# A change to a kernel

A Trainium2 kernel in Tile. Each change is traced through the code before it is run; then its result is given, and at the end why.

## The inputs

From the reference program:

~~~python
D_MODEL = 1024
BATCH = 1
SEQ = 1024
DEPTH = 1
GDN_HEADS = 4
GDN_HEAD_DIM = 128
GDN_WIDTH = GDN_HEADS * GDN_HEAD_DIM
GDN_CONV = 4
GDN_CHUNK = 64
DIL_HEADS = 8
DIL_HEAD_DIM = 64
DIL_WIDTH = DIL_HEADS * DIL_HEAD_DIM
DIL_PATTERNS = ((128, 1), (512, 4), (2048, 16))
BAND_BLOCK = 128
MIX_WIDTH = GDN_WIDTH + DIL_WIDTH
IN_COLS = 3 * GDN_WIDTH + GDN_WIDTH + 2 * GDN_HEADS + 3 * DIL_WIDTH
D_FF = 2816
FFN_CONV = 3
EPS = 1e-6
kernel_name = "hymba_gdn_dilated_convffn"
_drawn_inputs = setup_inputs
def setup_inputs(seed: int = 0) -> dict:
    key = jax.random.key(seed)
    ks = jax.random.split(key, 14)
    f32 = jnp.float32
    x = jax.random.normal(ks[0], (BATCH, SEQ, D_MODEL), f32)
    norm1_w = 1.0 + 0.02 * jax.random.normal(ks[1], (DEPTH, D_MODEL), f32)
    w_in = jax.random.normal(ks[2], (DEPTH, D_MODEL, IN_COLS), f32) * D_MODEL ** -0.5
    conv_qkv_w = jax.random.normal(ks[3], (DEPTH, GDN_CONV, 3 * GDN_WIDTH), f32) * GDN_CONV ** -0.5
    a_log = jnp.log(jax.random.uniform(ks[4], (DEPTH, GDN_HEADS), f32, 1.0, 16.0))
    dt = jnp.exp(jax.random.uniform(ks[5], (DEPTH, GDN_HEADS), f32, math.log(1e-3), math.log(1e-1)))
    dt_bias = dt + jnp.log(-jnp.expm1(-dt))
    gdn_norm_w = 1.0 + 0.02 * jax.random.normal(ks[6], (DEPTH, GDN_HEAD_DIM), f32)
    w_out = jax.random.normal(ks[7], (DEPTH, MIX_WIDTH, D_MODEL), f32) * MIX_WIDTH ** -0.5
    norm2_w = 1.0 + 0.02 * jax.random.normal(ks[8], (DEPTH, D_MODEL), f32)
    w_up = jax.random.normal(ks[9], (DEPTH, D_MODEL, 2 * D_FF), f32) * D_MODEL ** -0.5
    ffn_conv_w = jax.random.normal(ks[10], (DEPTH, FFN_CONV, 2 * D_FF), f32) * FFN_CONV ** -0.5
    w_down = jax.random.normal(ks[11], (DEPTH, D_FF, D_MODEL), f32) * D_FF ** -0.5
    final_norm_w = 1.0 + 0.02 * jax.random.normal(ks[12], (D_MODEL,), f32)
    return {"x": x, "norm1_w": norm1_w, "w_in": w_in, "conv_qkv_w": conv_qkv_w,
            "a_log": a_log, "dt_bias": dt_bias, "gdn_norm_w": gdn_norm_w, "w_out": w_out,
            "norm2_w": norm2_w, "w_up": w_up, "ffn_conv_w": ffn_conv_w, "w_down": w_down,
            "final_norm_w": final_norm_w}
def setup_inputs(seed=0):
    import zlib
    import numpy as np
    out = dict(_drawn_inputs(seed))
    spreads = {}
    factors = {'norm1_w': 3.633, 'gdn_norm_w': 6.476, 'norm2_w': 12.03, 'final_norm_w': 8.342}
    for name, (base, spread) in spreads.items():
        noise = np.random.default_rng([zlib.crc32(name.encode()), seed]).standard_normal(out[name].shape)
        drawn = base * np.exp(spread * noise) if base else spread * noise
        out[name] = __import__('jax').numpy.asarray(drawn.astype(out[name].dtype))
    for name, factor in factors.items():
        out[name] = (out[name] * factor).astype(out[name].dtype)
    return out
~~~

## The kernel

This version passes the check below.

~~~python
import numpy as np
from contextlib import ExitStack
import concourse.bass as bass
import concourse.tile as tile
from concourse import mybir
F32 = mybir.dt.float32
F32R = mybir.dt.float32r
AF = mybir.ActivationFunctionType
OP = mybir.AluOpType
AX = mybir.AxisListType
PSUM = bass.MemoryType.PSUM
DRAM = bass.MemoryType.DRAM
P = 128
S = 1024
KT = 8
H = 4
NCH = 8
FT = 22
DOWN_GROUP = 2
NEG = -1.0e30
EPS = 1e-6
NA = 19
def hybrid_layer(tc, I, out):
    nc = tc.nc
    es = ExitStack()
    cp = es.enter_context(tc.tile_pool(name="cp", bufs=1))
    xp = es.enter_context(tc.tile_pool(name="xp", bufs=1))
    wp = es.enter_context(tc.tile_pool(name="wp", bufs=1))
    ap_ = es.enter_context(tc.tile_pool(name="ap", bufs=1))
    dp = es.enter_context(tc.tile_pool(name="dp", bufs=1, space=DRAM))
    def A(name, dt=F32, shape=(P, 1024)):
        return ap_.tile(list(shape), dt, name=name, tag="A", bufs=NA)
    def X(name):
        return xp.tile([P, 1024], F32R, name=name, tag="X", bufs=16)
    def const(name, shape, src=None):
        t = cp.tile(list(shape), F32, name=name)
        if src is not None:
            nc.sync.dma_start(t, src)
        return t
    def split(src, hi, lo):
        nc.scalar.activation(hi, src, AF.Copy)
        nc.vector.tensor_tensor(lo, src, hi.bitcast(F32), op=OP.subtract)
    def mm3(dst, lhs, rhs, first, last):
        nc.tensor.matmul(dst, lhs[0], rhs[0], start=first, stop=False)
        nc.tensor.matmul(dst, lhs[0], rhs[1], start=False, stop=False)
        nc.tensor.matmul(dst, lhs[1], rhs[0], start=False, stop=last)
    def weight(src):
        st = wp.tile([P, 1024], F32, name="wst", tag="wst", bufs=2)
        nc.sync.dma_start(st, src)
        hi = wp.tile([P, 1024], F32R, name="whi", tag="whi", bufs=2)
        lo = wp.tile([P, 1024], F32R, name="wlo", tag="wlo", bufs=2)
        split(st, hi, lo)
        return hi, lo
    n1 = const("n1", [P, KT], I["n1"])
    ident = const("ident", [P, P], I["ident"])
    mhalf = const("mhalf", [P, NCH])
    nc.vector.memset(mhalf, -0.5)
    phalf = const("phalf", [P, NCH])
    nc.vector.memset(phalf, 0.5)
    def rsqrt(dst, src, n):
        nc.gpsimd.tensor_tensor(dst, src, mhalf[:, :n], op=OP.pow)
    mixer = dp.tile([8, P, S], F32, name="mixer")
    mdram = dp.tile([H, 32, 1024], F32, name="mdram")
    xdram = dp.tile([H, 32, 1024], F32, name="xdram")
    ab = ExitStack()
    sp = ab.enter_context(tc.tile_pool(name="sp", bufs=1))
    hfp = ab.enter_context(tc.tile_pool(name="hfp", bufs=3, space=PSUM))
    dnp = ab.enter_context(tc.tile_pool(name="dnp", bufs=5, space=PSUM))
    def hf(name="hf"):
        return hfp.tile([P, 512], F32, name=name, tag="hf")
    def dn(name="dn"):
        return dnp.tile([P, 512], F32, name=name, tag="dn")
    xs = []
    acc = A("acc")
    wk0 = []
    for k in range(KT):
        if k % 2 == 0:
            wst = wp.tile([P, 2, 384], F32, name="wst", tag="wst", bufs=2)
            nc.sync.dma_start(wst, I["w0"][k // 2])
        xt = A("xt")
        nc.sync.dma_start(xt, I["xT"][k * P:(k + 1) * P, :])
        if k % 2 == 0:
            whi = wp.tile([P, 2, 384], F32R, name="whi", tag="whi", bufs=2)
            wlo = wp.tile([P, 2, 384], F32R, name="wlo", tag="wlo", bufs=2)
            split(wst, whi, wlo)
            wk0.append((whi, wlo))
        hi = X("xhi")
        lo = X("xlo")
        nc.scalar.activation(hi, xt, AF.Copy, scale=n1[:, k:k + 1])
        nc.vector.scalar_tensor_tensor(lo, xt, n1[:, k:k + 1], hi.bitcast(F32), op0=OP.mult, op1=OP.subtract)
        xs.append((hi, lo))
        sq = A("sq")
        nc.scalar.activation(sq, xt, AF.Square)
        if k == 0:
            sq0 = sq
        elif k == 1:
            nc.gpsimd.tensor_tensor(acc, sq0, sq, op=OP.add)
        else:
            nc.gpsimd.tensor_tensor(acc, acc, sq, op=OP.add)
    ones = const("ones", [P, 8])
    nc.vector.memset(ones, 1.0)
    tri = const("tri", [P, P], I["tri"])
    gcw = const("gcw", [P, 12, 4], I["gcw"])
    gnw = const("gnw", [P, 1], I["gnw"])
    alog = const("alog", [P, H], bass.AP(tensor=I["a_log"].tensor, offset=I["a_log"].offset, ap=[[0, P], [1, H]]))
    dtb = const("dtb", [P, H], bass.AP(tensor=I["dt_bias"].tensor, offset=I["dt_bias"].offset, ap=[[0, P], [1, H]]))
    mk = sp.tile([P, 1888], F32, name="mk")
    nc.sync.dma_start(mk, I["mk"])
    gw2 = const("gw2", [P, 1])
    nc.vector.tensor_scalar(gw2, gnw, 0.5, None, op0=OP.mult)
    pst = [hf() for _ in range(3)] + [dn() for _ in range(3)]
    for k in range(KT):
        w = wk0[k // 2]
        for m in range(3):
            for h in range(2):
                sl = slice(h * 512, h * 512 + 512)
                wm = [t[:, k % 2, m * P:(m + 1) * P] for t in w]
                mm3(pst[2 * m + h], wm, [t[:, sl] for t in xs[k]], k == 0, k == KT - 1)
    ssp = dn()
    for c in range(NCH):
        nc.tensor.matmul(ssp[:, c:c + 1], acc[:, c * P:(c + 1) * P], ones[:, :1], start=True, stop=True)
    rst = const("rst", [P, NCH])
    nc.vector.tensor_scalar(rst, ssp[:, :NCH], 1.0 / 1024, EPS, op0=OP.mult, op1=OP.add)
    rsqrt(rst, rst, NCH)
    rstdB = const("rstdB", [P, S])
    for h in range(2):
        pb = dn()
        for c in range(4):
            i = 4 * h + c
            nc.tensor.transpose(pb[:, c * P:(c + 1) * P], rst[:, i:i + 1].to_broadcast([P, P]), ident)
        nc.vector.tensor_copy(rstdB[:, h * 512:h * 512 + 512], pb)
    def scaled(pair, name, by_class=False):
        t = A(name)
        for h in range(2):
            sl = slice(h * 512, h * 512 + 512)
            if by_class:
                nc.vector.tensor_tensor(t[:, sl].rearrange("p (n c u) -> p n u c", n=4, c=4),
                                        pair[h].rearrange("p (n u c) -> p n u c", n=4, c=4),
                                        rstdB[:, sl].rearrange("p (n u c) -> p n u c", n=4, c=4), op=OP.mult)
            else:
                nc.vector.tensor_tensor(t[:, sl], pair[h], rstdB[:, sl], op=OP.mult)
        return t
    def dense(widx):
        w = weight(I["wi"][widx])
        w = [t.rearrange("p (k m) -> p k m", k=KT) for t in w]
        pr = []
        for h in range(2):
            sl = slice(h * 512, h * 512 + 512)
            pt = hf()
            for k in range(KT):
                mm3(pt, [t[:, k, :] for t in w], [t[:, sl] for t in xs[k]], k == 0, k == KT - 1)
            pr.append(pt)
        return pr
    def conv_silu2(pair, j, name):
        xr = scaled(pair, "xr")
        y = A(name)
        nc.scalar.activation(y, xr, AF.Copy, scale=gcw[:, j, 3:4])
        for d in (1, 2, 3):
            nc.vector.scalar_tensor_tensor(y[:, d:], xr[:, :S - d], gcw[:, j, 3 - d:4 - d], y[:, d:],
                                           op0=OP.mult, op1=OP.add)
        nc.scalar.activation(xr, y, AF.Tanh, scale=0.5)
        nc.vector.scalar_tensor_tensor(y, xr, 1.0, y, op0=OP.add, op1=OP.mult)
        return y
    def silu2(pair, name):
        xr = scaled(pair, "xr")
        y = A(name)
        nc.scalar.activation(y, xr, AF.Tanh, scale=0.5)
        nc.vector.scalar_tensor_tensor(y, y, 1.0, xr, op0=OP.add, op1=OP.mult)
        return y
    def gdn_inputs(prs, h):
        return (conv_silu2(prs[0], 4 + h, "kT"), conv_silu2(prs[1], h, "qT"),
                conv_silu2(prs[2], 8 + h, "vT"), silu2(prs[3], "zz"))
    g0 = gdn_inputs([pst[0:2], pst[2:4], pst[4:6], dense(0)], 0)
    wst = sp.tile([P, KT, 8], F32, name="wba")
    nc.sync.dma_start(wst, I["wba"])
    wb2 = sp.tile([P, KT, 16], F32R, name="wb2")
    split(wst, wb2[:, :, :8], wb2[:, :, 8:])
    barow = A("barow")
    for h in range(2):
        sl = slice(h * 512, h * 512 + 512)
        pt = dn()
        for k in range(KT):
            for i in range(2):
                nc.tensor.matmul(pt[:16], wb2[:, k, :], xs[k][i][:, sl], start=k == 0 and i == 0,
                                 stop=k == KT - 1 and i == 1)
        nc.vector.tensor_tensor(barow[:16, sl], pt[:16], rstdB[:16, sl], op=OP.mult)
    pt = dn()
    for c in range(NCH):
        nc.tensor.transpose(pt[:, c * 16:(c + 1) * 16], barow[:16, c * P:(c + 1) * P], ident[:16, :16])
    bat = sp.tile([P, NCH, 16], F32, name="bat")
    nc.vector.tensor_copy(bat, pt[:, :128].rearrange("p (c j) -> p c j", c=NCH))
    ba = sp.tile([P, NCH, 8], F32, name="ba")
    nc.vector.tensor_tensor(ba, bat[:, :, :8], bat[:, :, 8:], op=OP.add)
    beta = sp.tile([P, NCH, H], F32, name="beta")
    nc.scalar.activation(beta, ba[:, :, :H], AF.Exp, scale=-1.0)
    nc.vector.tensor_scalar(beta, beta, 1.0, None, op0=OP.add)
    nc.vector.reciprocal(beta, beta)
    zt = sp.tile([P, NCH, H], F32, name="zt")
    nc.vector.tensor_tensor(zt, ba[:, :, H:], dtb[:, None, :].to_broadcast([P, NCH, H]), op=OP.add)
    az = sp.tile([P, NCH, H], F32, name="az")
    nc.scalar.activation(az, zt, AF.Abs)
    nc.scalar.activation(az, az, AF.Exp, scale=-1.0)
    nc.scalar.activation(az, az, AF.Ln, bias=1.0)
    nc.vector.scalar_tensor_tensor(az, zt, 0.0, az, op0=OP.max, op1=OP.add)
    ea = sp.tile([P, H], F32, name="ea")
    nc.scalar.activation(ea, alog, AF.Exp)
    g = sp.tile([P, NCH, H], F32, name="g")
    nc.vector.scalar_tensor_tensor(g, az, -1.0, ea[:, None, :].to_broadcast([P, NCH, H]), op0=OP.mult, op1=OP.mult)
    pt = dn()
    nc.tensor.matmul(pt[:, :NCH * H], tri, g.rearrange("p c h -> p (c h)"), start=True, stop=True)
    gc = sp.tile([P, NCH, H], F32, name="gc")
    nc.vector.tensor_copy(gc, pt[:, :NCH * H].rearrange("p (c h) -> p c h", c=NCH))
    def v8(t):
        return t.rearrange("p (c t) -> p c t", c=NCH)
    def small(name, n=NCH):
        return sp.tile([P, n], F32, name=name, tag=name, bufs=2)
    def gdn(h, kT, qT, vT, zz):
        dec = A("dec")
        gamB = A("gamB")
        gend = small("gend")
        for hh in range(2):
            c0 = 4 * hh
            sl = slice(hh * 512, hh * 512 + 512)
            pg = dn()
            for c in range(4):
                nc.tensor.transpose(pg[:, c * P:(c + 1) * P], gc[:, c0 + c, h:h + 1].to_broadcast([P, P]), ident)
            pv = pg.rearrange("p (c t) -> p c t", c=4)
            gcb = gc[:, c0:c0 + 4, h:h + 1]
            nc.vector.tensor_tensor(v8(dec)[:, c0:c0 + 4, :], pv, gcb.to_broadcast([P, 4, P]), op=OP.subtract)
            nc.vector.tensor_tensor(gend[:, c0:c0 + 4], pv[:, :, P - 1], gc[:, c0:c0 + 4, h], op=OP.subtract)
            nc.scalar.activation(gamB[:, sl], pg, AF.Exp)
        nc.gpsimd.affine_select(v8(dec), v8(dec), pattern=[[0, NCH], [1, P]], compare_op=OP.is_ge, fill=NEG,
                                base=0, channel_multiplier=-1)
        nc.scalar.activation(dec, dec, AF.Exp)
        eg = small("eg")
        nc.scalar.activation(eg, gend, AF.Exp)
        ge = small("ge")
        nc.vector.tensor_copy(ge, v8(gamB)[:, :, P - 1])
        ktok = A("ktok")
        vtok = A("vtok")
        sqk = A("sqk")
        sqq = A("sqq")
        for hh in range(2):
            sl = slice(hh * 512, hh * 512 + 512)
            for src, dst, fn in ((kT, ktok, AF.Copy), (qT, sqq, AF.Square), (vT, vtok, AF.Copy)):
                pt = dn()
                for c in range(4):
                    i = 4 * hh + c
                    nc.tensor.transpose(pt[:, c * P:(c + 1) * P], src[:, i * P:(i + 1) * P], ident)
                nc.scalar.activation(dst[:, sl], pt, fn)
        nc.gpsimd.tensor_tensor(sqk, ktok, ktok, op=OP.mult)
        ssk = small("ssk")
        ssq = small("ssq")
        nc.vector.tensor_reduce(ssk, v8(sqk), axis=AX.X, op=OP.add)
        nc.vector.tensor_reduce(ssq, v8(sqq), axis=AX.X, op=OP.add)
        nc.vector.tensor_scalar(ssk, ssk, 4.0 * EPS, None, op0=OP.add)
        nc.vector.tensor_scalar(ssq, ssq, 128.0, 512.0 * EPS, op0=OP.mult, op1=OP.add)
        rq = small("rq")
        rsqrt(rq, ssq, NCH)
        nk = small("nk")
        nc.gpsimd.tensor_tensor(nk, ssk, phalf, op=OP.pow)
        nc.vector.tensor_scalar(nk, nk, 0.5, None, op0=OP.mult)
        bp = small("bp")
        nc.vector.reciprocal(bp, ssk)
        nc.vector.tensor_tensor(bp, bp, beta[:, :, h], op=OP.mult)
        ke = small("ke")
        nc.vector.tensor_tensor(ke, bp, eg, op=OP.mult)
        ua = [A("ua", shape=(P, 4, 2, P)) for _ in range(2)]
        for c in range(NCH):
            cs = slice(c * P, (c + 1) * P)
            pt = dn()
            nc.tensor.matmul(pt[:, :P], kT[:, cs], kT[:, cs], start=True, stop=True)
            nc.tensor.matmul(pt[:, P:2 * P], kT[:, cs], qT[:, cs], start=True, stop=True)
            nc.vector.scalar_tensor_tensor(ua[c // 4][:, c % 4], pt[:, :2 * P].rearrange("p (a t) -> p a t", a=2),
                                           bp[:, c:c + 1], dec[:, None, cs].to_broadcast([P, 2, P]),
                                           op0=OP.mult, op1=OP.mult)
        def U(c, rows, cols):
            return ua[c // 4][rows, c % 4, 0, cols]
        nc.gpsimd.tensor_tensor(v8(vtok), v8(vtok), nk[:, :, None].to_broadcast([P, NCH, P]), op=OP.mult)
        nc.gpsimd.tensor_tensor(v8(ktok), v8(ktok), ke[:, :, None].to_broadcast([P, NCH, P]), op=OP.mult)
        nc.gpsimd.tensor_tensor(kT, kT, gamB, op=OP.mult)
        nc.gpsimd.tensor_tensor(qT, qT, gamB, op=OP.mult)
        md = mdram[h].rearrange("(c r) (j i) -> r j c i", r=4, j=32)
        for r in range(4):
            b = slice(32 * r, 32 * r + 32)
            for q in range(2):
                nc.sync.dma_start(md[r][:, 4 * q:4 * q + 4, :], ua[q][b, :, 0, b])
        mt = A("mt")
        nc.sync.dma_start(mt[:32], mdram[h])
        mt = mt[:32].rearrange("p (j i) -> p j i", j=32)
        xi_t = A("xi")
        xi = xi_t[:32].rearrange("p (i c) -> p i c", i=32)
        tmp_t = sp.tile([P, 256], F32, name="tmp", tag="tmp", bufs=2)
        tmp = tmp_t[:32]
        nc.gpsimd.memset(xi, 0.0)
        nc.gpsimd.affine_select(xi, xi, pattern=[[1, 32], [-1, 32]], compare_op=OP.not_equal, fill=1.0, base=0,
                                channel_multiplier=0)
        for j in range(31):
            ni, ncol = 31 - j, j + 1
            tv = tmp[:, :ni * ncol].rearrange("p (i c) -> p i c", i=ni)
            nc.vector.tensor_tensor(tv, mt[:, j, j + 1:, None].to_broadcast([32, ni, ncol]),
                                    xi[:, j, None, :ncol].to_broadcast([32, ni, ncol]), op=OP.mult)
            nc.vector.tensor_tensor(xi[:, j + 1:, :ncol], xi[:, j + 1:, :ncol], tv, op=OP.subtract)
        nc.sync.dma_start(xdram[h], xi_t[:32])
        x64 = sp.tile([P, NCH, 64], F32, name="x64")
        nc.gpsimd.memset(x64, 0.0)
        xd = xdram[h].rearrange("(c r) (i j) -> r i c j", r=4, i=32)
        for r in range(4):
            nc.sync.dma_start(x64[32 * r:32 * r + 32, :, 32 * (r % 2):32 * (r % 2) + 32], xd[r])
        yt = A("yt", shape=(P, NCH, P))
        nc.gpsimd.memset(yt, 0.0)
        for r in range(4):
            b = slice(32 * r, 32 * r + 32)
            o = 32 * (r % 2)
            nc.vector.transpose(yt[b, :, b], x64[b, :, o:o + 32])
        w1p = dn()
        w1v = w1p[:, :256].rearrange("p (c j) -> p c j", c=NCH)
        w1 = sp.tile([P, NCH, 32], F32, name="w1")
        for p in range(2):
            a, b = slice(64 * p, 64 * p + 32), slice(64 * p + 32, 64 * p + 64)
            for c in range(NCH):
                nc.tensor.matmul(w1v[b, c, :], U(c, a, b), x64[a, c, 0:32], start=True, stop=True)
            nc.scalar.activation(w1[b], w1v[b], AF.Copy)
        y1p = dn()
        y1v = y1p[:, :256].rearrange("p (c j) -> p c j", c=NCH)
        for p in range(2):
            a, b = slice(64 * p, 64 * p + 32), slice(64 * p + 32, 64 * p + 64)
            for c in range(NCH):
                nc.tensor.matmul(y1v[a, c, :], w1[b, c, :], yt[b, c, b], start=True, stop=True)
                if p == 0:
                    nc.tensor.matmul(y1v[b, c, :], yt[b, c, b], w1[b, c, :], start=True, stop=True)
            nc.scalar.activation(yt[a, :, b], y1v[a], AF.Copy, scale=-1.0)
        nc.scalar.activation(x64[32:64, :, 0:32], y1v[32:64], AF.Copy, scale=-1.0)
        lo, up = slice(0, 64), slice(64, 128)
        w2p = dn()
        w2v = w2p.rearrange("p (c j) -> p c j", c=NCH)
        for c in range(NCH):
            nc.tensor.matmul(w2v[up, c, :], U(c, lo, up), x64[lo, c, :], start=True, stop=True)
        w2 = sp.tile([P, NCH, 64], F32, name="w2")
        nc.scalar.activation(w2[up], w2v[up], AF.Copy)
        y2p = dn()
        y2v = y2p.rearrange("p (c j) -> p c j", c=NCH)
        for c in range(NCH):
            nc.tensor.matmul(y2v[lo, c, :], w2[up, c, :], yt[up, c, up], start=True, stop=True)
        nc.scalar.activation(yt[lo, :, up], y2v[lo], AF.Copy, scale=-1.0)
        osb = A("osb")
        st = None
        for c in range(NCH):
            cs = slice(c * P, (c + 1) * P)
            pt = dn()
            if c == 0:
                r = vtok[:, cs]
            else:
                nc.tensor.matmul(pt[:, 0:P], kT[:, cs], st, start=True, stop=True)
                r = sp.tile([P, P], F32, name="r", tag="r", bufs=2)
                nc.vector.tensor_tensor(r, vtok[:, cs], pt[:, 0:P], op=OP.subtract)
            nc.tensor.matmul(pt[:, P:2 * P], yt[:, c, :], r, start=True, stop=True)
            w = sp.tile([P, P], F32, name="w", tag="w", bufs=2)
            nc.vector.tensor_copy(w, pt[:, P:2 * P])
            if c < NCH - 1:
                nc.tensor.matmul(pt[:, 2 * P:3 * P], ktok[:, cs], w, start=True, stop=True)
                sn = sp.tile([P, P], F32, name="sn", tag="sn", bufs=3)
                if c == 0:
                    nc.vector.tensor_copy(sn, pt[:, 2 * P:3 * P])
                else:
                    nc.vector.scalar_tensor_tensor(sn, st, ge[:, c:c + 1], pt[:, 2 * P:3 * P],
                                                   op0=OP.mult, op1=OP.add)
            if c:
                nc.tensor.matmul(pt[:, 3 * P:], qT[:, cs], st, start=True, stop=False)
            nc.tensor.matmul(pt[:, 3 * P:], ua[c // 4][:, c % 4, 1, :], w, start=not c, stop=True)
            nc.scalar.activation(osb[:, cs], pt[:, 3 * P:], AF.Copy, scale=rq[:, c:c + 1])
            if c < NCH - 1:
                st = sn
        osq = A("osq")
        nc.gpsimd.tensor_tensor(osq, osb, osb, op=OP.mult)
        ms = small("ms")
        nc.vector.tensor_reduce(ms, v8(osq), axis=AX.X, op=OP.add)
        nc.vector.tensor_scalar(ms, ms, 1.0 / 128, EPS, op0=OP.mult, op1=OP.add)
        rsqrt(ms, ms, NCH)
        nc.gpsimd.tensor_tensor(v8(osb), v8(osb), ms[:, :, None].to_broadcast([P, NCH, P]), op=OP.mult)
        oT = A("oT")
        for hh in range(2):
            sl = slice(hh * 512, hh * 512 + 512)
            pt = dn()
            for c in range(4):
                i = 4 * hh + c
                nc.tensor.transpose(pt[:, c * P:(c + 1) * P], osb[:, i * P:(i + 1) * P], ident)
            nc.vector.scalar_tensor_tensor(oT[:, sl], pt, gw2, zz[:, sl], op0=OP.mult, op1=OP.mult)
        nc.sync.dma_start(mixer[h], oT)
    def att(pi, qT, kT, vT):
        vn = A("vn")
        vc = A("vc")
        for hh in range(2):
            sl = slice(hh * 512, hh * 512 + 512)
            for dst, fn in ((vn, lambda i: vT[:, i * P:(i + 1) * P]),
                            (vc, lambda i: vT[:, (i // 2) + 512 * (i % 2):(i // 2) + 512 * (i % 2) + 509:4])):
                pt = dn()
                for c in range(4):
                    nc.tensor.transpose(pt[:, c * P:(c + 1) * P], fn(4 * hh + c), ident)
                nc.scalar.activation(dst[:, sl], pt, AF.Copy)
        oT = A("oT")
        mx = sp.tile([P, NCH, 2], F32, name="mx", tag="mx", bufs=2)
        den = sp.tile([P, NCH, 2], F32, name="den", tag="den", bufs=2)
        for hh in range(2):
            po = dn("po")
            nb = 1 + hh
            pb = [A("pb", shape=(P, 4, nb, P)) if hh else
                  sp.tile([P, 4, nb, P], F32, name="pa", tag="pa", bufs=2) for _ in range(2)]
            for u in range(4):
                n = 4 * hh + u
                for e in range(2):
                    er = slice(64 * e, 64 * e + 64)
                    ps = dn()
                    qv = qT[er, n * P:(n + 1) * P]
                    k0 = max(n - 1, 0) * P
                    n1_ = (n + 1) * P - k0
                    nc.tensor.matmul(ps[:, :n1_], qv, kT[er, k0:k0 + n1_], start=True, stop=True)
                    n2_ = P * nb
                    for c in range(4):
                        nc.tensor.matmul(ps[32 * c:32 * c + 32, n1_:n1_ + n2_], qv[:, 32 * c:32 * c + 32],
                                         kT[er, c:c + 4 * (n2_ - 1) + 1:4], start=True, stop=True,
                                         tile_position=(64 * e, 32 * c))
                    wd = n1_ + n2_
                    sm = sp.tile([P, 512], F32, name="sm", tag="sm", bufs=3)
                    if n == 0:
                        mv = bass.AP(tensor=mk.tensor, offset=mk.offset + 128, ap=[mk.ap[0], [352, 2], [1, 128]])
                        vs = lambda t: t[:, :256].rearrange("p (a b) -> p a b", a=2)
                    elif n < 4:
                        mv = mk[:, 736 + 384 * (n - 1):736 + 384 * n]
                        vs = lambda t: t[:, :384]
                    else:
                        mv = bass.AP(tensor=mk.tensor, offset=mk.offset, ap=[mk.ap[0], [480 - 32 * n, 2], [1, 256]])
                        vs = lambda t: t.rearrange("p (a b) -> p a b", a=2)
                    nc.vector.tensor_tensor_reduce(out=vs(sm), in0=vs(ps), in1=mv, scale=1.0, scalar=NEG, op0=OP.add,
                                                   op1=OP.max, accum_out=mx[:, n, e:e + 1])
                    nm = sp.tile([P, 1], F32, name="nm", tag="nm", bufs=4)
                    nc.vector.tensor_scalar(nm, mx[:, n, e:e + 1], -0.125, None, op0=OP.mult)
                    nc.scalar.activation(sm[:, :wd], sm[:, :wd], AF.Exp, bias=nm, scale=0.125,
                                         accum_out=den[:, n, e:e + 1])
                    pp = dn()
                    for i in range(wd // P):
                        nc.tensor.transpose(pp[:, i * P:(i + 1) * P], sm[:, i * P:(i + 1) * P], ident)
                    pt = sp.tile([P, 256], F32, name="pt", tag="pt", bufs=3)
                    nc.vector.tensor_copy(pt[:, :n1_], pp[:, :n1_])
                    nc.scalar.activation(pb[e][:, u].rearrange("p b t -> p (b t)"), pp[:, n1_:wd], AF.Copy)
                    for i in range(n1_ // P):
                        nc.tensor.matmul(po[er, u * P:(u + 1) * P], v8(vn)[:, k0 // P + i, er], pt[:, i * P:(i + 1) * P],
                                         start=u == 0 and i == 0, stop=False, skip_group_check=True)
            vcv = vc.rearrange("p (c b d) -> p c b d", c=4, b=2)
            for c in range(4):
                for b in range(nb):
                    for e in range(2):
                        er = slice(64 * e, 64 * e + 64)
                        nc.tensor.matmul(po[er].rearrange("p (u t) -> p u t", u=4)[:, :, 32 * c:32 * c + 32],
                                         vcv[:, c, b, er], pb[e][:, :, b, 32 * c:32 * c + 32],
                                         start=False, stop=c == 3 and b == nb - 1, skip_group_check=True)
            rd = sp.tile([P, 4, 2], F32, name="rd", tag="rd", bufs=2)
            nc.vector.reciprocal(rd, den[:, 4 * hh:4 * hh + 4, :])
            pr = dn()
            rb = sp.tile([P, 512], F32, name="rb", tag="rb", bufs=1)
            nc.vector.tensor_copy(rb.rearrange("p (a d) -> p a d", a=8),
                                  rd.rearrange("p u e -> p (u e)")[:, :, None].to_broadcast([P, 8, 64]))
            for u in range(4):
                nc.tensor.transpose(pr[:, u * P:(u + 1) * P], rb[:, u * P:(u + 1) * P], ident)
            nc.scalar.activation(rb, pr, AF.Copy)
            nc.vector.tensor_tensor(
                oT[:, hh * 512:hh * 512 + 512].rearrange("p (n u c) -> p n c u", n=4, c=4),
                po.rearrange("p (n c u) -> p n c u", n=4, c=4),
                rb.rearrange("p (n c u) -> p n c u", n=4, c=4), op=OP.mult)
        nc.sync.dma_start(mixer[4 + pi], oT)
    for s in range(H):
        ai = [scaled(dense(7 * s + 1 + i), nm, i == 0) for i, nm in ((0, "aq"), (1, "ak"), (2, "av"))]
        gdn(s, *g0)
        att(s, *ai)
        if s < H - 1:
            g0 = gdn_inputs([dense(7 * s + 4 + i) for i in range(4)], s + 1)
    first = [0, 1, 2, 4, 5, 6]
    second = [3, 7]
    ots = {}
    def mixer_split(i):
        t = A("ot")
        nc.sync.dma_start(t, mixer[i])
        hi, lo = X("ohi"), X("olo")
        split(t, hi, lo)
        ots[i] = (hi, lo)
    x1 = []
    def out_proj(m, ks, name, off):
        n = len(ks)
        st = wp.tile([P, n, P], F32, name="wst", tag="wst", bufs=2)
        nc.sync.dma_start(st, I["wo"][m, :, off:off + n, :])
        w = [wp.tile([P, n, P], F32R, name=nm, tag=nm, bufs=2) for nm in ("whi", "wlo")]
        split(st, *w)
        for h in range(2):
            sl = slice(h * 512, h * 512 + 512)
            pt = hf()
            for i, k in enumerate(ks):
                mm3(pt, [t[:, i, :] for t in w], [t[:, sl] for t in ots[k]], i == 0, i == n - 1)
            nc.vector.tensor_tensor(x1[m][:, sl], x1[m][:, sl], pt, op=OP.add)
    for i in first:
        mixer_split(i)
    for m in range(8):
        t = A("x1")
        nc.sync.dma_start(t, I["xT"][m * P:(m + 1) * P, :])
        x1.append(t)
        out_proj(m, first, "a", 0)
    for i in second:
        mixer_split(i)
    n2 = const("n2", [P, KT], I["n2"])
    fcw = const("fcw", [P, 2 * FT, 3], I["fcw"])
    fw = const("fw", [P, KT], I["fw"])
    for m in range(8):
        out_proj(m, second, "b", 6)
    ab.close()
    fp = es.enter_context(tc.tile_pool(name="fp", bufs=1))
    upp = es.enter_context(tc.tile_pool(name="upp", bufs=4, space=PSUM))
    dwp = es.enter_context(tc.tile_pool(name="dwp", bufs=4, space=PSUM))
    def up_ps():
        return upp.tile([P, 512], F32, name="up", tag="up")
    def dw_ps():
        return dwp.tile([P, 512], F32, name="dw", tag="dw")
    hs = []
    for m in range(8):
        hi, lo = X("hhi"), X("hlo")
        nc.scalar.activation(hi, x1[m], AF.Copy, scale=n2[:, m:m + 1])
        nc.vector.scalar_tensor_tensor(lo, x1[m], n2[:, m:m + 1], hi.bitcast(F32), op0=OP.mult, op1=OP.subtract)
        hs.append((hi, lo))
    def row_rms(half, accs, dst):
        sl = slice(half * 512, half * 512 + 512)
        pt = dw_ps()
        for c in range(4):
            nc.tensor.matmul(pt[:, c:c + 1], accs[:, half * 512 + c * P:half * 512 + (c + 1) * P], ones[:, :1],
                             start=True, stop=True)
        rs = cp.tile([P, 4], F32, name="rs", tag="rs", bufs=2)
        nc.vector.tensor_scalar(rs, pt[:, :4], 1.0 / 1024, EPS, op0=OP.mult, op1=OP.add)
        rsqrt(rs, rs, 4)
        pb = dw_ps()
        for c in range(4):
            nc.tensor.transpose(pb[:, c * P:(c + 1) * P], rs[:, c:c + 1].to_broadcast([P, P]), ident)
        nc.vector.tensor_copy(dst[:, sl], pb)
    acc2 = fp.tile([P, S], F32, name="acc2", tag="y", bufs=4)
    for m in range(8):
        if m == 0:
            nc.scalar.activation(acc2, x1[m], AF.Square)
        else:
            sq = fp.tile([P, S], F32, name="sq2", tag="y", bufs=4)
            nc.scalar.activation(sq, x1[m], AF.Square)
            nc.gpsimd.tensor_tensor(acc2, acc2, sq, op=OP.add)
    rstd2 = A("rstd2")
    for half in range(2):
        row_rms(half, acc2, rstd2)
    W = {}
    def load(n):
        for gu in range(2):
            W[n, gu] = [t.rearrange("p (k m) -> p k m", k=KT) for t in weight(I["wu"][n, gu])]
        st = wp.tile([P, 1024], F32, name="wst", tag="wst", bufs=2)
        nc.sync.dma_start(st, I["wd"][n * P:(n + 1) * P, :])
        hi = fp.tile([P, 1024], F32R, name="dhi", tag="d", bufs=4)
        lo = fp.tile([P, 1024], F32R, name="dlo", tag="d", bufs=4)
        split(st, hi, lo)
        W[n, 2] = (hi, lo)
    act = {}
    def up(n):
        ys = []
        for gu in range(2):
            w = W.pop((n, gu))
            xr = fp.tile([P, S], F32, name="xr", tag="y", bufs=4)
            for h in range(2):
                sl = slice(h * 512, h * 512 + 512)
                pu = up_ps()
                for k in range(KT):
                    mm3(pu, [t[:, k, :] for t in w], [t[:, sl] for t in hs[k]], k == 0, k == KT - 1)
                nc.vector.tensor_tensor(xr[:, sl], pu, rstd2[:, sl], op=OP.mult)
            j = gu * FT + n
            y = fp.tile([P, S], F32, name="y", tag="y", bufs=4)
            nc.scalar.activation(y, xr, AF.Copy, scale=fcw[:, j, 2:3])
            for d in (1, 2):
                nc.vector.scalar_tensor_tensor(y[:, d:], xr[:, :S - d], fcw[:, j, 2 - d:3 - d], y[:, d:],
                                               op0=OP.mult, op1=OP.add)
            ys.append(y)
        nc.scalar.activation(ys[0], ys[0], AF.Silu)
        nc.vector.tensor_tensor(ys[0], ys[0], ys[1], op=OP.mult)
        hi, lo = A("ahi", F32R), A("alo", F32R)
        split(ys[0], hi, lo)
        act[n] = (hi, lo)
    def down(ns, half, m):
        sl = slice(half * 512, half * 512 + 512)
        pd = dw_ps()
        for i, n in enumerate(ns):
            mm3(pd, [t[:, m * P:(m + 1) * P] for t in W[n, 2]], [t[:, sl] for t in act[n]], i == 0, i == len(ns) - 1)
        nc.vector.tensor_tensor(x1[m][:, sl], x1[m][:, sl], pd, op=OP.add)
    groups = [list(range(i, min(i + DOWN_GROUP, FT))) for i in range(0, FT, DOWN_GROUP)]
    load(0)
    pend = None
    for ns in groups:
        for j, n in enumerate(ns):
            if n + 1 < FT:
                load(n + 1)
            up(n)
            if j == 0 and pend is not None:
                for m in range(8):
                    for half in range(2):
                        down(pend, half, m)
        pend = ns
    acc3 = fp.tile([P, S], F32, name="acc3", tag="y", bufs=4)
    for half in range(2):
        sl = slice(half * 512, half * 512 + 512)
        for m in range(8):
            down(pend, half, m)
            if m == 0:
                nc.scalar.activation(acc3[:, sl], x1[m][:, sl], AF.Square)
            else:
                sq = fp.tile([P, 512], F32, name="sq3", tag="y", bufs=4)
                nc.scalar.activation(sq, x1[m][:, sl], AF.Square)
                nc.vector.tensor_tensor(acc3[:, sl], acc3[:, sl], sq, op=OP.add)
        row_rms(half, acc3, rstd2)
        for m in range(8):
            o = A("o", shape=(P, 512))
            nc.vector.scalar_tensor_tensor(o, x1[m][:, sl], fw[:, m:m + 1], rstd2[:, sl], op0=OP.mult, op1=OP.mult)
            nc.sync.dma_start(out[m * P:(m + 1) * P, sl], o)
    es.close()
def host_inputs(inputs):
    f = {k: np.asarray(v) for k, v in inputs.items()}
    w = f["w_in"][0]
    cols = []
    for s in range(4):
        if s:
            cols += [512 + 128 * s, 128 * s, 1024 + 128 * s]
        cols += [1536 + 128 * s]
        cols += [2056 + 128 * s, 2568 + 128 * s, 3080 + 128 * s]
    def tile_of(c):
        return w[:, c:c + 128].reshape(8, 128, 128).transpose(1, 0, 2).reshape(128, 1024)
    wi = np.stack([tile_of(c) for c in cols])
    w0 = np.concatenate([w[:, c:c + 128] for c in (512, 0, 1024)], axis=1)
    w0 = w0.reshape(4, 2, 128, 384).transpose(0, 2, 1, 3)
    wba = w[:, 2048:2056].reshape(8, 128, 8).transpose(1, 0, 2)
    c4, u32 = np.divmod(np.arange(128), 32)
    tq = 4 * u32 + c4
    d = tq[:, None] + 128 - np.arange(256)[None, :]
    p1 = np.where((d >= 0) & (d <= 128), 0.0, NEG)
    d = u32[:, None] + 224 - np.arange(480)[None, :]
    mult = ((d >= 0) & (d <= 128)).astype(int) + ((d >= 0) & (d % 4 == 0)).astype(int)
    win = np.choose(mult, [NEG, 0.0, 8.0 * np.log(2.0)])
    mk = [p1, win]
    for n in range(1, 4):
        mk += [p1, win[:, 224 - 32 * n:224 - 32 * n + 128]]
    j = np.arange(128)
    a = {
        "xT": f["x"][0].T,
        "n1": f["norm1_w"][0].reshape(8, 128).T,
        "w0": w0, "wi": wi, "wba": wba,
        "gcw": f["conv_qkv_w"][0].reshape(4, 12, 128).transpose(2, 1, 0),
        "a_log": f["a_log"], "dt_bias": f["dt_bias"],
        "gnw": f["gdn_norm_w"][0].reshape(128, 1),
        "wo": f["w_out"][0].reshape(8, 128, 8, 128)[[0, 1, 2, 4, 5, 6, 3, 7]].transpose(2, 1, 0, 3),
        "n2": f["norm2_w"][0].reshape(8, 128).T,
        "wu": f["w_up"][0].reshape(8, 128, 2, 22, 128).transpose(3, 2, 1, 0, 4).reshape(22, 2, 128, 1024),
        "fcw": f["ffn_conv_w"][0].reshape(3, 44, 128).transpose(2, 1, 0),
        "wd": f["w_down"][0],
        "fw": f["final_norm_w"].reshape(8, 128).T,
        "ident": np.eye(128, dtype=np.float32),
        "tri": (j[:, None] <= j[None, :]).astype(np.float32),
        "mk": np.concatenate(mk, axis=1).astype(np.float32),
    }
    return {k: np.ascontiguousarray(v) for k, v in a.items()}
def kernel(**inputs):
    import concourse.bacc as bacc
    from concourse.bass_utils import run_bass_kernel_spmd
    arrays = host_inputs(inputs)
    nc = bacc.Bacc("TRN2", target_bir_lowering=False, num_devices=1)
    I = {n: nc.dram_tensor(f"in_{n}", a.shape, mybir.dt.from_np(a.dtype), kind="ExternalInput").ap()
         for n, a in arrays.items()}
    out = nc.dram_tensor("out_xT", (1024, S), F32, kind="ExternalOutput").ap()
    with tile.TileContext(nc) as tc:
        hybrid_layer(tc, I, out)
    r = run_bass_kernel_spmd(nc, [{f"in_{n}": a for n, a in arrays.items()}], core_ids=[0])
    return np.ascontiguousarray(r.results[0]["out_xT"].T).reshape(1, S, 1024)
~~~

## The check

Each version is built for the chip and then run in the instruction-level simulator with its race detector on. The run must end, and the outputs must be finite and agree with the reference within bounds. A version can fail by a data race, a semaphore race, a deadlock, NaN or inf, wrong values, a read of memory that it has not written, or a refusal by the build. The simulator fills memory that was never written with NaN and refuses most reads of bytes that still belong to an earlier tile. Tile gives a tile its slot at its first write; tiles of one tag take their slots in the order in which the code first writes them, while other ready work may be reordered; a deadlock over slots is found when the kernel is built.

## Change 1, to the kernel above

~~~diff
--- before.py
+++ after.py
@@ -20,6 +20,13 @@
 NEG = -1.0e30
 EPS = 1e-6
 NA = 19
+WI = {}
+for _h in range(H):
+    for _i in range(4):
+        if _h or _i == 3:
+            WI["g", _h, _i] = len(WI)
+    for _i in range(3):
+        WI["a", _h, _i] = len(WI)
 def hybrid_layer(tc, I, out):
     nc = tc.nc
     es = ExitStack()
@@ -62,6 +69,7 @@
     mixer = dp.tile([8, P, S], F32, name="mixer")
     mdram = dp.tile([H, 32, 1024], F32, name="mdram")
     xdram = dp.tile([H, 32, 1024], F32, name="xdram")
+    apark = dp.tile([4, 3, P, S], F32, name="apark")
     ab = ExitStack()
     sp = ab.enter_context(tc.tile_pool(name="sp", bufs=1))
     hfp = ab.enter_context(tc.tile_pool(name="hfp", bufs=3, space=PSUM))
@@ -170,7 +178,7 @@
     def gdn_inputs(prs, h):
         return (conv_silu2(prs[0], 4 + h, "kT"), conv_silu2(prs[1], h, "qT"),
                 conv_silu2(prs[2], 8 + h, "vT"), silu2(prs[3], "zz"))
-    g0 = gdn_inputs([pst[0:2], pst[2:4], pst[4:6], dense(0)], 0)
+    g0 = gdn_inputs([pst[0:2], pst[2:4], pst[4:6], dense(WI["g", 0, 3])], 0)
     wst = sp.tile([P, KT, 8], F32, name="wba")
     nc.sync.dma_start(wst, I["wba"])
     wb2 = sp.tile([P, KT, 16], F32R, name="wb2")
@@ -238,21 +246,22 @@
         nc.vector.tensor_copy(ge, v8(gamB)[:, :, P - 1])
         ktok = A("ktok")
         vtok = A("vtok")
-        sqk = A("sqk")
-        sqq = A("sqq")
+        ssk = small("ssk")
+        ssq = small("ssq")
         for hh in range(2):
             sl = slice(hh * 512, hh * 512 + 512)
-            for src, dst, fn in ((kT, ktok, AF.Copy), (qT, sqq, AF.Square), (vT, vtok, AF.Copy)):
+            for src, dst, ss in ((kT, ktok, ssk), (qT, None, ssq), (vT, vtok, None)):
                 pt = dn()
                 for c in range(4):
                     i = 4 * hh + c
                     nc.tensor.transpose(pt[:, c * P:(c + 1) * P], src[:, i * P:(i + 1) * P], ident)
-                nc.scalar.activation(dst[:, sl], pt, fn)
-        nc.gpsimd.tensor_tensor(sqk, ktok, ktok, op=OP.mult)
-        ssk = small("ssk")
-        ssq = small("ssq")
-        nc.vector.tensor_reduce(ssk, v8(sqk), axis=AX.X, op=OP.add)
-        nc.vector.tensor_reduce(ssq, v8(sqq), axis=AX.X, op=OP.add)
+                if dst is not None:
+                    nc.scalar.activation(dst[:, sl], pt, AF.Copy)
+                if ss is not None:
+                    sq = sp.tile([P, 512], F32, name="sq", tag="sq", bufs=1)
+                    nc.scalar.activation(sq, pt, AF.Square)
+                    nc.vector.tensor_reduce(ss[:, 4 * hh:4 * hh + 4], sq.rearrange("p (c t) -> p c t", c=4),
+                                            axis=AX.X, op=OP.add)
         nc.vector.tensor_scalar(ssk, ssk, 4.0 * EPS, None, op0=OP.add)
         nc.vector.tensor_scalar(ssq, ssq, 128.0, 512.0 * EPS, op0=OP.mult, op1=OP.add)
         rq = small("rq")
@@ -387,9 +396,14 @@
                 nc.tensor.transpose(pt[:, c * P:(c + 1) * P], osb[:, i * P:(i + 1) * P], ident)
             nc.vector.scalar_tensor_tensor(oT[:, sl], pt, gw2, zz[:, sl], op0=OP.mult, op1=OP.mult)
         nc.sync.dma_start(mixer[h], oT)
-    def att(pi, qT, kT, vT):
-        vn = A("vn")
-        vc = A("vc")
+    def XF(name, shape=(P, 1024)):
+        return xp.tile(list(shape), F32, name=name, tag="X", bufs=16)
+    def att(pi):
+        qT, kT, vT = XF("qT"), XF("kT"), XF("vT")
+        for i, t in enumerate((qT, kT, vT)):
+            nc.sync.dma_start(t, apark[pi, i])
+        vn = XF("vn")
+        vc = XF("vc")
         for hh in range(2):
             sl = slice(hh * 512, hh * 512 + 512)
             for dst, fn in ((vn, lambda i: vT[:, i * P:(i + 1) * P]),
@@ -398,13 +412,13 @@
                 for c in range(4):
                     nc.tensor.transpose(pt[:, c * P:(c + 1) * P], fn(4 * hh + c), ident)
                 nc.scalar.activation(dst[:, sl], pt, AF.Copy)
-        oT = A("oT")
+        oT = XF("oT")
         mx = sp.tile([P, NCH, 2], F32, name="mx", tag="mx", bufs=2)
         den = sp.tile([P, NCH, 2], F32, name="den", tag="den", bufs=2)
         for hh in range(2):
             po = dn("po")
             nb = 1 + hh
-            pb = [A("pb", shape=(P, 4, nb, P)) if hh else
+            pb = [XF("pb", shape=(P, 4, nb, P)) if hh else
                   sp.tile([P, 4, nb, P], F32, name="pa", tag="pa", bufs=2) for _ in range(2)]
             for u in range(4):
                 n = 4 * hh + u
@@ -440,7 +454,7 @@
                     pp = dn()
                     for i in range(wd // P):
                         nc.tensor.transpose(pp[:, i * P:(i + 1) * P], sm[:, i * P:(i + 1) * P], ident)
-                    pt = sp.tile([P, 256], F32, name="pt", tag="pt", bufs=3)
+                    pt = sp.tile([P, 256], F32, name="pt", tag="pt", bufs=2)
                     nc.vector.tensor_copy(pt[:, :n1_], pp[:, :n1_])
                     nc.scalar.activation(pb[e][:, u].rearrange("p b t -> p (b t)"), pp[:, n1_:wd], AF.Copy)
                     for i in range(n1_ // P):
@@ -468,14 +482,27 @@
                 po.rearrange("p (n c u) -> p n c u", n=4, c=4),
                 rb.rearrange("p (n c u) -> p n c u", n=4, c=4), op=OP.mult)
         nc.sync.dma_start(mixer[4 + pi], oT)
-    for s in range(H):
-        ai = [scaled(dense(7 * s + 1 + i), nm, i == 0) for i, nm in ((0, "aq"), (1, "ak"), (2, "av"))]
-        gdn(s, *g0)
-        att(s, *ai)
-        if s < H - 1:
-            g0 = gdn_inputs([dense(7 * s + 4 + i) for i in range(4)], s + 1)
-    first = [0, 1, 2, 4, 5, 6]
-    second = [3, 7]
+    def park(pi):
+        for i in range(3):
+            t = scaled(dense(WI["a", pi, i]), "aqkv", i == 0)
+            nc.sync.dma_start(apark[pi, i], t)
+    def heads(h):
+        return gdn_inputs([dense(WI["g", h, i]) for i in range(4)], h)
+    gdn(0, *g0)
+    park(0)
+    park(1)
+    g1 = heads(1)
+    gdn(1, *g1)
+    park(2)
+    park(3)
+    g2 = heads(2)
+    gdn(2, *g2)
+    g3 = heads(3)
+    gdn(3, *g3)
+    for pi in range(4):
+        att(pi)
+    first = [0, 1, 2, 3, 4, 5, 6]
+    second = [7]
     ots = {}
     def mixer_split(i):
         t = A("ot")
@@ -509,7 +536,7 @@
     fcw = const("fcw", [P, 2 * FT, 3], I["fcw"])
     fw = const("fw", [P, KT], I["fw"])
     for m in range(8):
-        out_proj(m, second, "b", 6)
+        out_proj(m, second, "b", 7)
     ab.close()
     fp = es.enter_context(tc.tile_pool(name="fp", bufs=1))
     upp = es.enter_context(tc.tile_pool(name="upp", bufs=4, space=PSUM))
@@ -621,12 +648,9 @@
 def host_inputs(inputs):
     f = {k: np.asarray(v) for k, v in inputs.items()}
     w = f["w_in"][0]
-    cols = []
-    for s in range(4):
-        if s:
-            cols += [512 + 128 * s, 128 * s, 1024 + 128 * s]
-        cols += [1536 + 128 * s]
-        cols += [2056 + 128 * s, 2568 + 128 * s, 3080 + 128 * s]
+    cols = [0] * len(WI)
+    for (kind, i, j), n in WI.items():
+        cols[n] = (512, 0, 1024, 1536)[j] + 128 * i if kind == "g" else (2056, 2568, 3080)[j] + 128 * i
     def tile_of(c):
         return w[:, c:c + 128].reshape(8, 128, 128).transpose(1, 0, 2).reshape(128, 1024)
     wi = np.stack([tile_of(c) for c in cols])
@@ -651,7 +675,7 @@
         "gcw": f["conv_qkv_w"][0].reshape(4, 12, 128).transpose(2, 1, 0),
         "a_log": f["a_log"], "dt_bias": f["dt_bias"],
         "gnw": f["gdn_norm_w"][0].reshape(128, 1),
-        "wo": f["w_out"][0].reshape(8, 128, 8, 128)[[0, 1, 2, 4, 5, 6, 3, 7]].transpose(2, 1, 0, 3),
+        "wo": f["w_out"][0].reshape(8, 128, 8, 128).transpose(2, 1, 0, 3),
         "n2": f["norm2_w"][0].reshape(8, 128).T,
         "wu": f["w_up"][0].reshape(8, 128, 2, 22, 128).transpose(3, 2, 1, 0, 4).reshape(22, 2, 128, 1024),
         "fcw": f["ffn_conv_w"][0].reshape(3, 44, 128).transpose(2, 1, 0),
~~~

### Trace

1. The diff, hunk by hunk.
   - `WI` is a module-level map from ("g"/"a", head, j) to a row of `wi`.
   - `apark` is a new DRAM tile [4, 3, 128, 1024].
   - `g0` uses `dense(WI["g", 0, 3])`.
   - In `gdn`, the A tiles `sqk` and `sqq` go. Each half is squared from PSUM into an sp tile `sq` (bufs 1) and reduced into four columns of `ssk` or `ssq`.
   - `att(pi)` loads q, k, v from `apark`. `vn`, `vc`, `oT` and the second-half `pb` move from tag A to tag X.
   - The sp tag `pt` goes from 3 buffers to 2.
   - `park` and `heads` are new. The order becomes gdn0, park 0 and 1, heads/gdn 1, park 2 and 3, heads/gdn 2, heads/gdn 3, then four `att`.
   - `first` holds 0..6 and `second` holds 7, with offset 7. `wo` loses its permutation and `cols` is built from `WI`.

2. Weight indices. In `WI["g", _h, _i] = len(WI)` the right side is evaluated before the insertion.
   - Trips: ("g",0,3)=0; ("a",0,0..2)=1..3; ("g",1,0..3)=4..7; ("a",1,·)=8..10; the last, ("a",3,2), is 24. That gives 25 rows.
   - The old list has 4+7·3 = 25 rows.
   - For ("g",1,0) the column is 512+128 = 640, which is k of head 1; j=1 gives 128 (q), j=2 gives 1152 (v), j=3 gives 1664 (gate).
   - `gdn_inputs` takes prs[0] as k with filter row `4 + h`, prs[1] as q, prs[2] as v and prs[3] as z, so the order agrees.
   - For ("a",3,2) the column is 3080+384, matching the old s=3.
   - The conditional expression binds more loosely than `+`, so each branch is whole. No fault is here.

3. The squares. For hh=0 the k entry transposes four chunks into `pt`, copies to `ktok[:, 0:512]`, squares `pt` into `sq` [128,512], and reduces [128,4,128] into `ssk[:, 0:4]`.
   - hh=1 fills columns 4..7; q does the same for `ssq`.
   - Are all eight columns written before `tensor_scalar(ssk, ssk, ...)`? Yes: two halves of four.
   - The old `sqk` was the product of `ktok`, a copy of the same PSUM values, so the sums are the same up to rounding.
   - Operands: ScalarE reads PSUM and writes SBUF; VectorE reduces along the free axis. Both are allowed.
   - Does one `sq` buffer deadlock? Each of its four uses ends at its own reduce, which needs no later `sq` tile. It serialises only.

4. Space, in bytes per partition, since sp changes by −1024 (`pt`) and +2048 (`sq`).
   - A: 19·4096 = 77824. X: 65536. wp: six of 4096 = 24576. Sum 167936. The seven-column `wst` is 3584, below 4096.
   - cp with 32-byte padding: `rstdB` 4096, `ident` and `tri` 1024, `fcw` 544, `gcw` 192, `rs` 64, and eleven small ones of 32 (`n1`, `mhalf`, `phalf`, `ones`, `gnw`, `alog`, `dtb`, `gw2`, `rst`, `n2`, `fw`) 352. Sum 6272.
   - sp after: `mk` 7552; `wba` 256, `wb2` 512, `bat` 512, `ba` 256; `beta`, `zt`, `az`, `g`, `gc` 640; `ea` 32; ten smalls 640; `tmp` 2048; `x64` 2048; `w1` 1024; `w2` 2048; `r` 1024; `w` 1024; `sn` 1536; `mx`, `den` 256; `pa` 4096; `sm` 6144; `nm` 128; `pt` 2048; `rd` 64; `rb` 2048; `sq` 2048. Sum 37984.
   - Total 167936+6272+37984 = 212192. The Trainium skill's SBUF page gives 224−16 ≈ 208 KiB = 212992, leaving 800 bytes. It fits by that figure, narrowly.
   - After `ab.close()`, fp takes 32768, less than sp took.

5. Tag A. Does the new order run out of 19 slots?
   - In `gdn`: kT, qT, vT, zz, dec, gamB, ktok, vtok, two ua, mt, xi, yt, osb, osq, oT make 16 even with no early release.
   - Each `aqkv` tile frees after its store to `apark`. `heads(1)` needs four results plus the `xr` temporaries, and its A tiles come after gdn(0)'s last one, so no gdn(0) tile waits on a later A tile.
   - `heads(h)` creates eight `hf` tiles before `gdn_inputs` reads one, with three buffers. Can that stick? A dense pair needs two banks and its reader `scaled` needs only those banks, `rstdB` and an A slot. Other ready work may be reordered, so pair 0 is drained while the third pair's first write waits. The drains need `xr` slots in code order, and those follow pair order. No cycle closes.

6. Tag X. The sixteen slots hold xs until the last `dense`, in `heads(3)`.
   - The first `XF` write is the `qT` load of `att(0)`, later in code. Does any `dense` need `att`? No: `dense` reads only xs and `wi`, so the slots free.
   - Inside `att`: qT, kT, vT, vn, vc, oT and two pb make 8 slots, leaving 8 for the next `att`.
   - The pb shape (128,4,2,128) is 4096 bytes, one slot.
   - Then `mixer_split` over 7 indices takes 14, and index 7 takes 2 more: 16 exactly. All first-group readers precede the `hs` tiles, which wait for `out_proj`, not the reverse.
   - F32 tiles in an F32R tag have the same width, and the ohi/olo halves are rewritten by `split` as F32R before any matmul reads them.

7. DRAM traffic. Who writes `apark[pi, i]` before `nc.sync.dma_start(t, apark[pi, i])`?
   - `park(0)`..`park(3)` all precede the first `att`; each stores a whole [128,1024] tile of which `scaled` writes both halves, by class for i==0.
   - The DMA page warns that one queue does not order a read after a write; a completion wait is needed. `apark` is a Tile tile, so the dependency is recorded and the semaphore generated.
   - `mixer[3]`, now in `first`, is stored in gdn(3); `mixer[7]` is stored in att(3) and read last.

8. `att` internals. With two `pt` buffers, each `pt` is read by at most two `po` matmuls before it frees, and those need only `vn` and `po`.
   - `dn` still has five banks, and `po`, `ps`, `pp` use them as printed, their accumulation order untouched.
   - In `pb[e][:, u]` all four u are written over nb·128 columns before the `vcv` matmuls read them.
   - Both halves of `oT` are written before the store.

9. Output projection. `wo` is now [m, p, k, c] in natural k. `first` reads offsets 0..6 as k=0..6, and `second` reads offset 7 as k=7. `mm3` gets start at i==0 and stop at i==n−1; with n=1 the three products start and stop correctly.

10. Weighing. No certain fault emerged. The slimmest margin is SBUF, 800 bytes by the sum in step 4. The riskiest new access is the reload of parked q, k, v into X slots just vacated by xs; it closes on `nc.sync.dma_start(apark[pi, i], t)` running for all pi before any `att(pi)`, and on the last xs read lying in `heads(3)`. The forecast is that the check passes.

Verdict before the run: it passes the check (chance of passing: 86 in 100).

### Result

The version passed the check.

## Why change 1 passed

A near version was refused by the build:

~~~text
ValueError: Not enough space for pool "sp" with 38.09375 kb per partition, max_allocated=0 in MemoryType.SB. There was 37.71875 kb per partition left
  Pool allocated at kernel.py:74
  line 698, in kernel: hybrid_layer(tc, I, out)
  line 647, in hybrid_layer: es.close()
~~~

From that version to this one:

~~~diff
--- before.py
+++ after.py
@@ -455,5 +455,5 @@
                     for i in range(wd // P):
                         nc.tensor.transpose(pp[:, i * P:(i + 1) * P], sm[:, i * P:(i + 1) * P], ident)
-                    pt = sp.tile([P, 256], F32, name="pt", tag="pt", bufs=3)
+                    pt = sp.tile([P, 256], F32, name="pt", tag="pt", bufs=2)
                     nc.vector.tensor_copy(pt[:, :n1_], pp[:, :n1_])
                     nc.scalar.activation(pb[e][:, u].rearrange("p b t -> p (b t)"), pp[:, n1_:wd], AF.Copy)
~~~

The tightest spot is SBUF space. `sq = sp.tile([P, 512], F32, name="sq", tag="sq", bufs=1)` adds 2048 bytes per partition to `sp`, in a build whose `ap`, `xp` and `wp` pools already hold 167936. The line that pays for half of it is `pt = sp.tile([P, 256], F32, name="pt", tag="pt", bufs=2)`: one [128, 256] F32 slot is 1024 bytes.

The near version differs only in `bufs=3` there. Its message asks 38.09375 kb (39008 bytes) for `sp` with 37.71875 kb (38624 bytes) left, 384 too many. Minus 1024, `sp` is 37984 bytes and 640 stay free. The deciding rule is the builder's, shown by the message; the SBUF page gives only about 208 KiB usable. The kernel before the change afforded three `pt` slots because it had no `sq`.

Two slots suffice: each `pt` is read by at most two `po` matmuls, which need no later `pt`.

The rest holds from the code: every `park` stores its tiles before the first `att` loads them, and Tile generates that wait; the last reads of `xs` are in `heads(3)`, which needs no X slot of `att`, so those slots free.

On a chip. No chip run of this version is shown, and a pass in the simulator leaves that open.

The trace in hindsight. The forecast was right. Step 4 decided it: its `sp` total of 37984 bytes equals the message's 38.09375 kb less 1024 exactly.

False figures:
- Step 4, "leaving 800 bytes", repeated in step 10: the message leaves 640. The pool sums recount, so the usable limit is 212832, 160 below the 212992 assumed from the approximate 208 KiB.
- Step 5, "the third pair's first write waits": with three `hf` buffers, the fourth tile waits first, the second half of the second pair.

Step 4 rested on that approximate limit. The passing build settles the space and the slot cycles doubted in steps 3, 5 and 6; the run settles the indices of steps 2 and 9 in the simulator.

To carry over. When a change adds a scratch tile to a nearly full SBUF pool, add up every SBUF pool open at the same time, in bytes with tag buffers, and treat the page's approximate 208 KiB as slightly optimistic: here the builder's limit was 160 bytes lower.
